# A change to a kernel

A Trainium2 kernel in raw Bass. Each change is traced through the code before it is run; then its result is given, and at the end why.

## The inputs

From the reference program:

~~~python
D_MODEL = 1024
BATCH = 1
SEQ = 512
DEPTH = 2
CHUNK = 64
N_META = 16
D_FF = 2816
N_BRANCH = 3
BRANCH_W = 512
RW_HEADS = 8
RW_HEAD = 64
RW_LORA_W = 64
RW_LORA_A = 64
RW_LORA_G = 128
RW_COLS = 3 * BRANCH_W + RW_LORA_W + RW_LORA_A + RW_LORA_G
RW_GN_EPS = 64e-5
ML_HEADS = 4
ML_HEAD = 128
ML_CONV = 4
ML_CHUNK = 64
ML_COLS = 4 * BRANCH_W + 2 * ML_HEADS
DSA_HEADS = 8
DSA_HEAD = 64
DSA_LATENT = 128
IDX_HEADS = 8
IDX_HEAD = 64
TOPK_MAX = 256
QBLOCK = 128
DSA_COLS = BRANCH_W + DSA_LATENT + IDX_HEADS * IDX_HEAD + IDX_HEAD + IDX_HEADS
GATE_COLS = N_BRANCH * D_MODEL
N_IN = RW_COLS + ML_COLS + DSA_COLS + GATE_COLS
NORM_EPS = 1e-6
kernel_name = "hybrid_rwkv7_mlstm_dsa_macaron_encoder"
_drawn_inputs = setup_inputs
def setup_inputs(seed: int = 0) -> dict:
    key = jax.random.key(seed)
    ks = iter(jax.random.split(key, 32))
    f32 = jnp.float32
    def nrm(shape, scale):
        return jax.random.normal(next(ks), shape, f32) * scale
    return {
        "x": nrm((BATCH, SEQ, D_MODEL), 1.0),
        "meta_tokens": nrm((N_META, D_MODEL), 1.0),
        "norm_gain": 1.0 + nrm((DEPTH, 6, D_MODEL), 0.02),
        "ffn_w_in": nrm((DEPTH, 2, D_MODEL, 2 * D_FF), D_MODEL ** -0.5),
        "ffn_w_out": nrm((DEPTH, 2, D_FF, D_MODEL), D_FF ** -0.5),
        "w_in": nrm((DEPTH, D_MODEL, N_IN), D_MODEL ** -0.5),
        "rw_mu": jax.random.uniform(next(ks), (DEPTH, RW_COLS), f32),
        "rw_w0": jnp.linspace(-6.5, -1.5, BRANCH_W, dtype=f32) + nrm((DEPTH, BRANCH_W), 0.1),
        "rw_w_up": nrm((DEPTH, RW_LORA_W, BRANCH_W), RW_LORA_W ** -0.5),
        "rw_a0": nrm((DEPTH, BRANCH_W), 0.1),
        "rw_a_up": nrm((DEPTH, RW_LORA_A, BRANCH_W), RW_LORA_A ** -0.5),
        "rw_g_up": nrm((DEPTH, RW_LORA_G, BRANCH_W), RW_LORA_G ** -0.5),
        "rw_k_k": 0.85 + nrm((DEPTH, BRANCH_W), 0.02),
        "rw_k_a": 1.0 + nrm((DEPTH, BRANCH_W), 0.02),
        "rw_r_k": nrm((DEPTH, RW_HEADS, RW_HEAD), 0.1),
        "rw_gn_gain": 1.0 + nrm((DEPTH, BRANCH_W), 0.02),
        "rw_gn_bias": nrm((DEPTH, BRANCH_W), 0.02),
        "ml_conv_w": nrm((DEPTH, ML_CONV, 2 * BRANCH_W), ML_CONV ** -0.5),
        "ml_conv_b": nrm((DEPTH, 2 * BRANCH_W), 0.02),
        "ml_i_bias": nrm((DEPTH, ML_HEADS), 0.1),
        "ml_f_bias": jnp.linspace(3.0, 6.0, ML_HEADS, dtype=f32) + nrm((DEPTH, ML_HEADS), 0.1),
        "ml_norm_gain": 1.0 + nrm((DEPTH, BRANCH_W), 0.02),
        "dsa_kv_norm": 1.0 + nrm((DEPTH, DSA_LATENT), 0.02),
        "dsa_w_uk": nrm((DEPTH, DSA_HEADS, DSA_HEAD, DSA_LATENT), DSA_HEAD ** -0.5),
        "dsa_w_uv": nrm((DEPTH, DSA_HEADS, DSA_LATENT, DSA_HEAD), DSA_LATENT ** -0.5),
        "w_branch": nrm((DEPTH, N_BRANCH, BRANCH_W, D_MODEL), BRANCH_W ** -0.5),
        "w_out": nrm((DEPTH, D_MODEL, D_MODEL), D_MODEL ** -0.5),
    }
def setup_inputs(seed=0):
    import zlib
    import numpy as np
    out = dict(_drawn_inputs(seed))
    spreads = {}
    factors = {'rw_k_k': 3.073,
     'rw_gn_gain': 2.938,
     'ml_conv_b': 2.812,
     'ml_i_bias': 64.0,
     'ml_norm_gain': 2.836,
     'dsa_kv_norm': 3.766}
    for name, (base, spread) in spreads.items():
        noise = np.random.default_rng([zlib.crc32(name.encode()), seed]).standard_normal(out[name].shape)
        drawn = base * np.exp(spread * noise) if base else spread * noise
        out[name] = __import__('jax').numpy.asarray(drawn.astype(out[name].dtype))
    for name, factor in factors.items():
        out[name] = (out[name] * factor).astype(out[name].dtype)
    return out
~~~

## The kernel

This version passes the check below. Parts that the changes do not touch are left out, as marked.

~~~python
import math
from contextlib import ExitStack
import numpy as np
import concourse.bass as bass
from concourse import mybir
F32 = mybir.dt.float32
F32R = mybir.dt.float32r
ALU = mybir.AluOpType
ACT = mybir.ActivationFunctionType
AX = mybir.AxisListType.X
ds = bass.ds
P = 128
# ... lines 13 to 26 left out
CH = 64
NG = -(-T // CH)
NFULL = T // CH
# ... lines 30 to 35 left out
T_R, T_K, T_V, T_WA, T_G = 0, 4, 8, 12, 13
# ... lines 37 to 42 left out
ST_ = [(s, min(P, T - s)) for s in range(0, T, P)]
# ... lines 44 to 60 left out
        self.start, self.per = self.n, per
# ... lines 62 to 66 left out
def build_program(nc, x, meta_tokens, norm_gain, ffn_w_in, ffn_w_out, w_in, rw_mu, rw_w0, rw_w_up,
# ... lines 68 to 71 left out
    with ctx:
# ... lines 73 to 77 left out
        def S(name):
            if name not in named:
                if len(named) == len(signals):
                    signals.append(sem(f"signal{len(signals)}"))
                named[name] = signals[len(named)]
            return named[name]
# ... lines 84 to 86 left out
        PS = ctx.enter_context(nc.psum_tensor("PS", [P, 8, 512], F32))
# ... lines 88 to 92 left out
        ident = sb(ctx, "ident", [P, P])
# ... lines 94 to 96 left out
        eye2 = sb(ctx, "eye2", [P, 64])
# ... lines 98 to 125 left out
        def token_sums(src, weights, nw):
            for m in range(4):
                for j, (t0, n) in enumerate(ST_):
                    c = 4 * nw * j + nw * m
                    last = nc.tensor.matmul(PS[0:n, 0, c:c + nw], src(m)[:, t0:t0 + n], weights, start=True, stop=True)
# ... lines 131 to 136 left out
        def token_spread(lhs, m):
            for j, (t0, n) in enumerate(ST_):
                last = nc.tensor.matmul(spread(m)[:, t0:t0 + n], lhs(j)[0:n], ident[0:n, 0:n], start=True, stop=True)
            return last
        def token_square_sums(bank, src, first, last):
            for j, (t0, n) in enumerate(ST_):
                ins = nc.tensor.matmul(PS[0:n, bank, 64 * j:64 * j + 64], src[:, t0:t0 + n], ones[:, 0:64],
# ... lines 144 to 153 left out
        class Params:
# ... lines 155 to 157 left out
            def load(self, sp, l):
# ... lines 159 to 165 left out
                for src in (rw_mu, rw_w0, rw_a0, rw_k_k, rw_k_a, None, rw_gn_gain, rw_gn_bias,
                            ml_norm_gain, dsa_kv_norm):
                    if src is None:
# ... lines 169 to 171 left out
                        continue
                    n = src.shape[-1] // P
                    sp.dma_start(pb[at:at + n, :], src[ds(l, 1)].rearrange("a (k p) -> (a k) p", p=P)
# ... lines 175 to 177 left out
            def turn(self, pe, bank):
                pe.wait_ge(S("params_come"), 13 * 16)
                nc.tensor.transpose(bank[:, 0:G_MU], self.pa[0:G_MU, :], ident[0:G_MU, 0:G_MU])
                n = G_END - G_MU
                nc.tensor.transpose(bank[:, G_MU:G_END], self.pb[0:n, :], ident[0:n, 0:n]
# ... lines 183 to 186 left out
        def phase_start(st):
            xt = sb(st, "xt", [P, 5, D_MODEL])
            firstp = Params(st)
            with nc.Block() as block:
# ... lines 191 to 197 left out
                def _(g):
                    own = Chain(g, pool_own)
                    own(g.memset(ident[:], 0.0))
                    own(g.affine_select(out=ident[:], in_=ident[:], compare_op=ALU.not_equal, fill=1.0,
                                        base=0, pattern=[[-1, P]], channel_multiplier=1))
                    g.sem_inc(S("ident"), 1)
                    g.memset(ones[:], 1.0).then_inc(S("ones_set"), 1)
                    own(g.memset(half_ones[:], 0.0))
                    for b in (0, 64):
                        own(g.memset(half_ones[b:b + 64, b:b + 64], 1.0))
                        own(g.tensor_copy(eye2[b:b + 64, :], ident[b:b + 64, b:b + 64]))
# ... lines 209 to 211 left out
                    for kind, (value, step, base, blocks) in enumerate((
# ... lines 213 to 231 left out
                def _(pe):
                    pe.wait_ge(S("ident"), 1)
                    for j, (t0, n) in enumerate(QT):
                        pe.wait_ge(S(f"tokens_come{j}"), 16)
                        for q in range(2):
                            if j >= 4:
                                pe.wait_ge(S("h_out"), 2 * (j - 4) + q + 1)
                            for f in range(4):
                                c = (4 * q + f) * P
                                last = nc.tensor.transpose(PS[:, 2 * (j % 4) + q, f * P:f * P + n],
                                                           xt[0:n, j, c:c + P], ident[0:n, 0:n])
# ... lines 243 to 250 left out
                def _(v):
                    nc.vector.memset(fo[:], 0.0).then_inc(dve_own, 1)
                    nc.vector.memset(ssq[:], 0.0).then_inc(dve_own, 1)
                    for j, (t0, n) in enumerate(QT):
# ... lines 255 to 259 left out
        class Lead:
# ... lines 261 to 272 left out
            def scalar(self, act, between=None):
# ... lines 274 to 279 left out
                for k in range(KD):
                    act.wait_ge(S("h_new"), k + 1)
                    if self.later:
                        nc.scalar.activation(uh[:, k], h[:, k], ACT.Copy, scale=self.gain(k)).then_inc(S("u_high"), 1)
# ... lines 284 to 291 left out
                else:
                    self.root(act, 1)
                    for k in range(KD):
                        act.wait_ge(S("normed"), k + 1)
                        nc.scalar.activation(uh[:, k], self.ring[k % 4], ACT.Copy).then_inc(S("u_high"), 1)
                        if between:
                            between(act, k)
            def spread_out(self, pe, x):
                pe.wait_ge(S("rsqrt"), x + 1)
                for j, (t0, n) in enumerate(ST_):
                    last = nc.tensor.matmul(self.spread[:, t0:t0 + n],
                                            self.rq[0:n, x, j:j + 1].broadcast_to([n, P]), ident[0:n, 0:n],
# ... lines 304 to 323 left out
            def factor(self, v, own, x):
                full = len(ST_) - 1
                m = ST_[full][1]
                rq = self.rq[:, x]
                sums = PS[:, self.bank if x else POST_BANK]
                nc.vector.tensor_scalar(rq[:, 0:full], sums[:, 0:64 * full:64], 1.0 / D_MODEL, EPS, ALU.mult, ALU.add)
                own(nc.vector.tensor_scalar(rq[0:m, full:full + 1], sums[0:m, 64 * full:64 * full + 1], 1.0 / D_MODEL,
# ... lines 331 to 386 left out
        class Out:
# ... lines 388 to 393 left out
            def put(self, act, m, ready):
# ... lines 395 to 402 left out
                nc.scalar.activation(cut.of(fo[:, m]), ps, ACT.Copy, scale=self.gs[:, m:m + 1]
# ... lines 404 to 414 left out
        def phase_ffn(hh, hl, l, which, pre, gain, cut):
            with ExitStack() as st:
# ... lines 417 to 430 left out
                with nc.Block() as block:
                    @block.sync
                    def _(sp):
                        def load(n, r, src):
                            sp.wait_ge(S("split"), n + 1)
                            sp.sem_inc(S("asked"), 1)
                            sp.dma_start(W[:, r, 0:src.shape[1]], src).then_inc(landed[r], 16)
                        sp.sem_inc(S("split"), R)
                        for n, (t, k0) in enumerate(first):
# ... lines 440 to 524 left out
                    def _(act):
                        def high(n, turn, r, nk):
# ... lines 527 to 529 left out
                            nc.scalar.activation(WH[:, r, 0:nk], W[:, r, 0:nk], ACT.Copy).then_inc(S("high"), 1)
# ... lines 531 to 592 left out
        def phase_merge(gates, vg, y0, y_of, mh, ml, ring, l, gain, cut, st):
# ... lines 594 to 612 left out
            at_unit = {u: i for i, u in enumerate(units)}
            gate_ps = lambda n: PS[:, 2 * (n % 2):2 * (n % 2) + cut.a, 0:cut.n]
            branch_ps = lambda q: PS[:, 4 + 2 * (q % 2):4 + 2 * (q % 2) + cut.a, 0:cut.n]
            NG = 2 * KD - EARLY
            done = S("unit_done")
            out = Out(st, gain, 1.0, done, cut)
            with nc.Block() as block:
                @block.sync
                def _(sp):
                    for u, (kind, s, m, k0) in enumerate(units):
                        if u < R:
                            continue
                        if u >= 2 * R:
                            sp.wait_ge(S("split"), u - 2 * R + 1)
                        src = (wb[:, 4 * s:4 * s + 4, m * P:(m + 1) * P] if kind == "b" else
                               wo[:, k0:k0 + 4, m * P:(m + 1) * P] if kind == "o" else
                               wv[:, k0:k0 + 4, C_GATE + s * D_MODEL + m * P:C_GATE + s * D_MODEL + (m + 1) * P])
                        sp.dma_start(W[:, u % R], src).then_inc(landed[u % R], 16)
# ... lines 631 to 637 left out
                def _(act):
                    def high(u):
                        act.wait_ge(landed[u % R], 16 * (u // R))
                        act.wait_ge(done, u - R + 1)
                        nc.scalar.activation(WH[:, u % R], W[:, u % R], ACT.Copy).then_inc(S("high"), 1)
                    def y_high(s, k):
                        if s == 2:
                            act.wait_ge(done, at_unit["b", 0, KD - 1, 0] + 1)
                        nc.scalar.activation(high_of[s][:, k, cut.t0:T], y_of[s][:, k, cut.t0:T], ACT.Copy
# ... lines 647 to 652 left out
                    for u in range(NU + R):
# ... lines 654 to 660 left out
                        if u < R:
                            continue
# ... lines 663 to 670 left out
                def _(pe):
                    for u, (kind, s, m, k0) in enumerate(units):
# ... lines 673 to 740 left out
        def phase_end(st):
            ot = sb(st, "ot", [P, 4, D_MODEL])
            with nc.Block() as block:
                @block.tensor
                def _(pe):
                    for j in range(4):
                        for q in range(2):
# ... lines 748 to 750 left out
                            for f in range(4):
                                last = nc.tensor.transpose(PS[:, n % 4, f * P:(f + 1) * P],
                                                           h[:, 4 * q + f, N_META + j * P:N_META + (j + 1) * P],
                                                           ident[:])
# ... lines 755 to 767 left out
        def phase_rwkv(pj, pj_dsa, tok, y_of, l, st):
            s1, s2, s3, s4 = (sb(st, f"rw_s{i}", [P, 4, T]) for i in range(4))
# ... lines 770 to 782 left out
            per_parity = half_ones[:].rearrange("p (a b) -> p a b", b=64)[:, :, 0]
            r_, k_, v_ = pj[:, T_R:T_R + 4], pj[:, T_K:T_K + 4], pj[:, T_V:T_V + 4]
            yb, a_, kh = y_of
            fl = lambda t: t.rearrange("p a n -> p (a n)")
            col = lambda c, m: prm[:, c + m:c + m + 1]
            bank2 = lambda m: PS[:, 2 * m:2 * m + 2, 0:H2]
            spread2 = lambda m: PS[:, 2 * (m % 2):2 * (m % 2) + 2, 0:H2]
            b_, p_, c_ = k_, a_, s4
# ... lines 791 to 796 stand in the diff
            lead = Lead(early, [s4[:, 0], s4[:, 1]], G_NORM + 2 * KD, (0, 2, 6), True)
            ORDER = (T_WA,) + tuple(range(T_K, T_K + 4)) + (T_G,) + tuple(range(T_R, T_R + 4)) + tuple(
                range(T_V, T_V + 4))
            nrw = len(ORDER)
            columns = [((0, P * t, P),) for t in ORDER] + [((0, C_DSA + P * t, P),) for t in range(9)] + [
                ((0, C_KIDX, 72), (72, C_IG, 8))]
            dense = Dense(early, w_in[ds(l, 1)].rearrange("a (k p) n -> p (a k) n", p=P), columns, None, (4, 6, 2, 0) + (4, 6) * 10,
# ... lines 804 to 806 left out
            with nc.Block() as block:
                @block.sync
                def _(sp):
                    for u in range(dense.RING):
                        dense.load(sp, u)
                    for dst, src in ((lora[0:64], rw_w_up), (lora[64:P], rw_a_up), (gup[:], rw_g_up)):
                        sp.dma_start(dst, src[ds(l, 1)].rearrange("a k n -> (a k) n")).then_inc(loaded, 16)
# ... lines 814 to 819 left out
                def _(g):
                    for u in range(8):
                        dense.low(g, u)
                    g.memset(s3[:], 1.0).then_inc(S("starts"), 1)
                    g.wait_ge(S("starts"), 1)
                    g.memset(full(s3)[:, :, :, 0:1], 0.0)
                    g.memset(s3[:, :, NFULL * CH:NFULL * CH + 1], 0.0).then_inc(S("starts"), 1)
# ... lines 827 to 829 left out
                def _(v):
# ... lines 831 to 837 left out
                    def scaled(i):
                        v.wait_ge(S("d_unit"), max(4, dense.per * (i + 1)))
                        t, n = i - nrw, P if i - nrw < 9 else 80
                        if i < nrw:
# ... lines 842 to 849 left out
                    def mix(i):
# ... lines 851 to 856 left out
                        v.sem_inc(S("mixed"), 1)
                    mix(0)
                    for m in range(4):
                        mix(1 + m)
                        nc.vector.tensor_scalar(kh[:, m], k_[:, m], col(G_KK, m), None, ALU.mult
# ... lines 862 to 866 left out
                    own(nc.vector.tensor_tensor_scan(fl(s2[:]), fl(s3[:]), fl(s1[:]), 0.0, ALU.mult, ALU.add))
                    mix(7)
                    nc.vector.tensor_tensor(s1[:], s2[:], s1[:], ALU.subtract).then_inc(S("logs"), 1)
# ... lines 870 to 876 left out
                    for m in range(4):
                        mix(10 + m)
                        v.wait_ge(S("kappa_spread"), m + 1)
                        own(nc.vector.tensor_tensor(halves(kh[:, m]), halves(kh[:, m]), spread2(m), ALU.mult))
# ... lines 881 to 887 left out
                    scaled(nrw)
                    own(nc.vector.tensor_tensor(c_[:], k_, s3[:], ALU.mult))
                    own(nc.vector.tensor_tensor(a_, a_, kh, ALU.mult))
                    scaled(nrw + 1)
                    own(nc.vector.tensor_tensor(b_, a_, s3[:], ALU.mult))
                    own(nc.vector.tensor_tensor(p_, kh, s1[:], ALU.mult))
                    v.sem_inc(S("kh_used"), 1)
                    scaled(nrw + 2)
# ... lines 896 to 908 stand in the diff
                    v.wait_ge(S("small_turned"), 1)
                    nc.vector.tensor_copy(tok[0:N_META, 0], PS[0:N_META, 0, 0:16])
                    own(nc.vector.tensor_copy(tok[:, 1:5], PS[:, 0, 16:80].rearrange("p (j c) -> p j c", c=16)))
                @block.scalar
                def _(act):
                    def sigmoid(i):
                        act.wait_ge(S("lora"), i + 1)
                        m = i % 4
                        dst, c = (s1[:, m], G_W0) if i < 4 else (a_[:, m], G_A0)
                        nc.scalar.activation(halves(dst), slot(i), ACT.Sigmoid, bias=col(c, m)
                                             ).then_inc(S("sigmoid"), 1)
                    def decay(dst, src, scale):
                        nc.scalar.activation(dst, src, ACT.Exp, scale=scale).then_inc(S("decays"), 1)
                    def copied(i):
                        t = ORDER[i]
                        act.wait_ge(S("d_out"), i + 1)
                        nc.scalar.activation(pj[:, t], raw[:, i % RAW], ACT.Copy, scale=omm[:, t:t + 1]
                                             ).then_inc(S("copied"), 1)
                    def after(given):
                        if given % KD == 0 and given <= KD * nrw:
# ... lines 929 to 939 left out
                    act.wait_ge(S("mixed"), 1)
                    nc.scalar.activation(th[64:P], pj[64:P, T_WA], ACT.Copy)
# ... lines 942 to 957 left out
                    act.wait_ge(S("mixed"), 6)
# ... lines 959 to 961 left out
                    nc.scalar.activation(s4[:], kh, ACT.Square).then_inc(S("kappa_squares"), 1)
# ... lines 963 to 965 left out
                    decay(s3[:], s2[:], -DECAY)
                    after(76)
                    decay(s1[:], s1[:], DECAY)
                    after(80)
                    act.wait_ge(S("decays"), 1)
                    decay(s2[:], s2[:], DECAY)
                    after(84)
                    act.wait_ge(S("kappa_recip"), 1)
# ... lines 974 to 979 stand in the diff
                def _(pe):
                    def lora_up(i):
                        b, m = 64 * (i // 4), i % 4
                        if i >= 2:
                            pe.wait_ge(S("sigmoid"), i - 1)
                        for a in range(2):
                            last = nc.tensor.matmul(slot(i)[:, a], lora[b:b + 64, m * P:(m + 1) * P],
                                                    th[b:b + 64, a * H2:(a + 1) * H2], start=True, stop=True)
                        last.then_inc(S("lora"), 1)
                    def spread_out(m):
# ... lines 990 to 992 left out
                        for j, (t0, n) in enumerate(ST_):
                            for a0, a1, b in ((t0, min(t0 + n, H2), 0), (max(t0, H2), t0 + n, 1)):
                                if a0 < a1:
                                    last = nc.tensor.matmul(slot(m)[:, b, a0 - b * H2:a1 - b * H2], wide[0:n, m, j],
                                                            ident[0:n, a0 - t0:a1 - t0], start=True, stop=True)
# ... lines 998 to 1022 left out
                    for j, (t0, n) in enumerate(QT):
                        last = nc.tensor.transpose(PS[0:n, 0, 16 * j:16 * j + 16], small[64:80, t0:t0 + n],
                                                   ident[64:80, 64:80])
# ... lines 1026 to 1031 left out
            tk = sb(rec, "tk", [P, 2, 3, 4, 64])
# ... lines 1033 to 1038 left out
            V, BT, CT = range(3)
            READ, WITHIN, OF_KEYS = range(3)
            LEN = [min(CH, T - g * CH) for g in range(NG)]
            tok = lambda g: slice(g * CH, g * CH + LEN[g])
            rows = lambda q, n: slice(64 * q, 64 * q + n)
            PAIR = ((0, 1), (2, 3))
            near_ps = PS[:, 0].rearrange("p (m k n) -> p m k n", m=4, k=2)
            reach_ps = lambda m, k: PS[:, 2 + m // 2, 192 * (m % 2) + 64 * k:192 * (m % 2) + 64 * k + 64]
# ... lines 1047 to 1053 stand in the diff
                def _(v):
                    tt = nc.vector.tensor_tensor
                    nc.vector.memset(state[:, 0], 0.0).then_inc(S("state"), 1)
                    for g in range(NG + 1):
                        p = g - 1
                        if g < NG:
                            v.wait_ge(S("near_made"), g + 1)
# ... lines 1061 to 1066 left out
                            tt(za[:], near[:, :, 0], eye2[:].unsqueeze(1).broadcast_to([P, 4, 64]), ALU.add).then_inc(S("first_factor"), 1)
# ... lines 1068 to 1077 left out
                        if g and LEN[p] == CH:
# ... lines 1079 to 1085 left out
                        if g and LEN[p] == CH:
# ... lines 1087 to 1097 left out
                        if g < NG:
# ... lines 1099 to 1101 left out
                            if LEN[g] == CH:
# ... lines 1103 to 1105 left out
                def _(act):
                    copy = lambda dst, src: nc.scalar.activation(dst, src, ACT.Copy)
                    for g in range(NG + 1):
                        p = g - 1
                        if g:
                            act.wait_ge(S("read"), g)
                            copy(xr[:], rps).then_inc(S("xr"), 1)
                            act.wait_ge(S("x0_made"), g)
                            copy(x0[:], xps).then_inc(S("x0"), 1)
                        if g < NG:
                            for a in range(2):
# ... lines 1117 to 1124 stand in the diff
                            last.then_inc(S("eighth"), 1)
                        if 0 < g <= KD:
                            act.wait_ge(S("u_scaled"), g)
                            nc.scalar.activation(normed[:], normed[:], ACT.Copy, scale=lead.gain(g - 1)
                                                 ).then_inc(S("u_normed"), 1)
                            act.wait_ge(S("u_normed"), g)
                            copy(uh[:, g - 1], normed[:]).then_inc(S("u_high"), 1)
                        if g < NG and LEN[g] == CH:
                            for a in range(2):
                                act.wait_ge(S("carry_made"), 2 * g + a + 1)
                                copy(carry[:, 2 * a:2 * a + 2], pair_ps(a)).then_inc(S("carry"), 1)
                        if g:
                            act.wait_ge(S("y_made"), g)
                            n = LEN[p]
                            copy(yb[:, :, p * CH:p * CH + n], yps[:, :, 0:n]).then_inc(S("y_out"), 1)
                @block.gpsimd
                def _(g_):
                    for g in range(NG):
# ... lines 1143 to 1146 left out
                        if g + 1 < NG:
                            end = (g + 1) * CH
# ... lines 1149 to 1156 left out
                def _(pe):
                    def mm(dst, lhs, rhs, start=True, stop=True):
                        return nc.tensor.matmul(dst, lhs, rhs, start=start, stop=stop, skip_group_check=True)
                    def grams(g, dst, mm_, kinds):
                        n = LEN[g]
                        for m in mm_:
                            for k, (lhs, rhs) in enumerate(kinds):
                                for q in range(2):
                                    last = mm(dst(m, k)[rows(q, n), 0:n], lhs[rows(q, 64), m, tok(g)],
                                              rhs[rows(q, 64), m, tok(g)])
                        return last
                    def product(dst, lhs, rhs, n, cols):
                        for q in range(2):
                            last = mm(dst[rows(q, n), 0:cols], lhs[rows(q, n), 0:n], rhs[rows(q, n), 0:cols])
                        return last
                    def near_grams(g):
                        if g:
                            pe.wait_ge(S("tokens"), g)
                        grams(g, lambda m, k: near_ps[:, m, k], range(4), ((b_, p_), (p_, b_))
                              ).then_inc(S("near_made"), 1)
                    def read(p):
                        n, s = LEN[p], p % 2
                        pe.wait_ge(S("reach"), p + 1)
                        pe.wait_ge(S("tokens"), p + 1)
                        for m in range(4):
                            for q in range(2):
                                mm(rps[rows(q, n), m], reach[rows(q, n), s, m, READ, 0:n], tk[rows(q, n), s, V, m],
                                   start=m == 0, stop=False)
                        pe.wait_ge(S("state"), p + 1)
                        for m in range(4):
                            for q in range(2):
                                last = mm(rps[rows(q, n), m], p_[rows(q, 64), m, tok(p)], state[rows(q, 64), s, m],
                                          start=False)
                        last.then_inc(S("read"), 1)
                    def reach_grams(g):
                        if g >= 2:
                            pe.wait_ge(S("y_out"), g - 1)
                        grams(g, reach_ps, range(4), ((c_, p_), (b_, r_), (c_, r_))).then_inc(S("reach_made"), 1)
                    def first_solution(p):
# ... lines 1196 to 1199 left out
                        for m in range(4):
                            last = product(xps[:, m], inv[:, m], xr[:, m], LEN[p], 64)
                        last.then_inc(S("x0_made"), 1)
                    def squares(g):
                        n = LEN[g]
# ... lines 1205 to 1212 left out
                    def second_solution(p):
                        pe.wait_ge(S("carry2"), p + 1)
                        pe.wait_ge(S("x0"), p + 1)
                        for m in range(4):
                            last = product(xps[:, m], carry2[:, m], x0[:, m], CH, 64)
                        last.then_inc(S("doubled"), 1)
                    def fourths(g):
                        n = LEN[g]
# ... lines 1221 to 1228 left out
                                last = product(zps[:, m], n2[:, m, 0], za[:, m], n, n)
                            last.then_inc(S("fourth_made"), 1)
                    def third_solution(p):
                        pe.wait_ge(S("x1"), p + 1)
                        for m in range(4):
                            last = product(xps[:, m], carry[:, m, 0], x1[:, m], CH, 64)
                        last.then_inc(S("solved"), 1)
# ... lines 1236 to 1245 stand in the diff
                        pe.wait_ge(S("second_factor"), g + 1)
                        for a in range(2):
                            pe.wait_ge(S("fourth"), 2 * g + a + 1)
                            for m in PAIR[a]:
                                product(nps(m, 0), n4[:, m, 1], n4[:, m, 0], n, n)
                                last = product(zps[:, m], n4[:, m, 0], zb[:, m], n, n)
                        last.then_inc(S("eighth_made"), 1)
                    def solution(p):
                        return x2 if LEN[p] == CH else x0
                    def new_state(p):
# ... lines 1256 to 1258 left out
                        for m in range(4):
                            for q in range(2):
                                mm(sps[rows(q, 64), m], tk[rows(q, CH), s, CT, m], tk[rows(q, CH), s, V, m],
                                   start=m == 0, stop=False)
                            for q in range(2):
                                last = mm(sps[rows(q, 64), m], tk[rows(q, CH), s, BT, m], u[rows(q, CH), m], start=False)
                        last.then_inc(S("state_made"), 1)
                    def inverses(g):
                        pe.wait_ge(S("eighth"), g + 1)
                        pe.wait_ge(S("third_factor"), g + 1)
                        for m in range(4):
                            last = product(zps[:, m], n8[:, m], za[:, m], LEN[g], LEN[g])
                        last.then_inc(S("inverse_made"), 1)
                    def outputs(p, a):
                        n, s, u = LEN[p], p % 2, solution(p)
                        for m in PAIR[a]:
                            for q in range(2):
                                mm(yps[rows(q, 64), m, 0:n], tk[rows(q, n), s, V, m],
                                   reach[rows(q, n), s, m, OF_KEYS, 0:n], start=m == 0, stop=False)
                            for q in range(2):
                                mm(yps[rows(q, 64), m, 0:n], u[rows(q, n), m], reach[rows(q, n), s, m, WITHIN, 0:n],
                                   start=False, stop=False)
                            for q in range(2):
                                last = mm(yps[rows(q, 64), m, 0:n], state[rows(q, 64), s, m], r_[rows(q, 64), m, tok(p)],
                                          start=False)
                        return last
                    def carries(g, a):
                        pe.wait_ge(S("inverse"), g + 1)
                        for m in PAIR[a]:
                            product(nps(m, 0), below[:, m], inv[:, m], CH, CH)
                            last = product(nps(m, 1), inv[:, m], below[:, m], CH, CH)
                        last.then_inc(S("carry_made"), 1)
                    def double_carries(g):
                        for a in range(2):
                            pe.wait_ge(S("carry"), 2 * g + a + 1)
                            for m in PAIR[a]:
                                last = product(zps[:, m], carry[:, m, 1], carry[:, m, 0], CH, CH)
                        last.then_inc(S("carry2_made"), 1)
                    for g in range(NG + 1):
                        p, makes, steps = g - 1, g < NG, g > 0
                        whole, was_whole = makes and LEN[g] == CH, steps and LEN[p] == CH
# ... lines 1300 to 1335 left out
            with nc.Block() as block:
# ... lines 1337 to 1340 left out
                def _(v):
                    own = Chain(v, dve_own)
                    stt = nc.vector.scalar_tensor_tensor
                    def bonus_terms(m):
                        stt(out=s2[:, m], in0=r_[:, m], scalar=col(G_RK, m), in1=c_[:, m],
                            op0=ALU.mult, op1=ALU.mult).then_inc(S("bonus_terms"), 1)
                    def bonus_out(m):
                        v.wait_ge(S("bonus"), m + 1)
                        nc.vector.tensor_tensor(halves(s1[:, m]), pair(B_PAIR[m]), halves(v_[:, m]), ALU.mult
# ... lines 1350 to 1354 left out
                    def joined(m):
                        v.wait_ge(S("scaled"), m + 1)
                        v.wait_ge(S("bonus_out"), m + 1)
                        stt(out=y[:, m], in0=y[:, m], scalar=col(G_GG, m), in1=s1[:, m], op0=ALU.mult, op1=ALU.add
# ... lines 1359 to 1387 left out
                def _(act):
                    for m in range(4):
                        act.wait_ge(S("centred"), m + 1)
                        nc.scalar.activation(s3[:, m], y[:, m], ACT.Square).then_inc(S("y_squares"), 1)
# ... lines 1392 to 1394 left out
                def _(pe):
                    def sums(src, weights, q, name):
                        for a in range(2):
                            last = nc.tensor.matmul(pair(q)[:, a], weights, src[:, a * H2:(a + 1) * H2],
                                                    start=True, stop=True)
                        last.then_inc(S(name), 1)
                    def squares(m):
                        pe.wait_ge(S("y_squares"), m + 1)
                        for j, (t0, n) in enumerate(ST_):
                            c = 8 * j + 2 * m
                            last = nc.tensor.matmul(PS[0:n, 0, c:c + 2], s3[:, m, t0:t0 + n], per_parity,
# ... lines 1406 to 1410 left out
                    def spread_out(m):
                        for j, (t0, n) in enumerate(ST_):
                            for b in range(2):
                                c = 8 * j + 2 * m + b
                                last = nc.tensor.matmul(spread(S_PAIR[m])[64 * b:64 * b + 64, t0:t0 + n],
                                                        rq[0:n, c:c + 1].broadcast_to([n, 64]), ident[0:n, 0:n],
# ... lines 1417 to 1442 left out
        class Dense:
# ... lines 1444 to 1485 left out
            def high(self, act, u):
# ... lines 1487 to 1490 left out
                nc.scalar.activation(self.WH[:, r], self.W[:, r], ACT.Copy).then_inc(S("d_high"), 1)
# ... lines 1492 to 1550 left out
        def phase_dsa(pj, tok, of_ml, y_of, l, st):
# ... lines 1552 to 1569 left out
            put = lambda act, t, ps: nc.scalar.activation(
                halves(of_ml[t] if t < 16 else pj[Q0 + t - 16]), ps, ACT.Copy)
# ... lines 1572 to 1587 left out
            with nc.Block() as block:
# ... lines 1589 to 1598 left out
                def _(pe):
# ... lines 1600 to 1621 left out
                    def turn(j, hd):
# ... lines 1623 to 1627 left out
                        for m in list(range(1, j + 1)) + [0]:
# ... lines 1629 to 1632 left out
                            last = nc.tensor.transpose(dst, lg[0:n, e % 3, k0:k0 + kn], ident[0:n, 0:n])
# ... lines 1634 to 1666 left out
                    for j, (t0, n) in enumerate(QT):
# ... lines 1668 to 1673 left out
                    for j, (t0, n) in enumerate(QT):
# ... lines 1675 to 1694 left out
                def _(act):
# ... lines 1696 to 1710 left out
                    def probabilities(j, hd):
# ... lines 1712 to 1715 left out
                        nc.scalar.activation(lg[0:n, q, 0:nk], lg[0:n, q, 0:nk], ACT.Copy, scale=stat[0:n, q, 3:4]
                                             ).then_inc(S("probs"), 1)
                    def turned_out(j, hd):
# ... lines 1719 to 1724 left out
                        if j:
                            nc.scalar.activation(pt[:, q, 1:j + 1, 0:n], PS[:, 4, 0:j * P].rearrange(
                                "p (m n) -> p m n", n=P)[:, :, 0:n], ACT.Copy)
                        nc.scalar.activation(pt[0:N_META, q, 0, 0:n], meta(j)[:, 0:n], ACT.Copy
                                             ).then_inc(S("probs_turned_out"), 1)
                    def values_out(j, a):
                        t0, n = QT[j]
                        act.wait_ge(S("value_made"), j * H // 2 + a + 1)
                        nc.scalar.activation(y_of[2][:, a, t0:t0 + n], PS[:, 5, 0:n], ACT.Copy).then_inc(S("y"), 1)
# ... lines 1734 to 1736 left out
                    for hd in range(H):
                        act.wait_ge(S("qlat_made"), hd + 1)
                        m = hd % 2 + 1
                        nc.scalar.activation(halves(qlat[:, hd]), PS[:, 2 * m:2 * m + 2, 0:H2], ACT.Copy,
# ... lines 1741 to 1744 left out
                    for j, (t0, n) in enumerate(QT):
# ... lines 1746 to 1774 left out
                def _(v):
# ... lines 1776 to 1802 left out
                    for j, (t0, n) in enumerate(QT):
                        own(nc.vector.tensor_scalar(wi[0:n, j], tok[0:n, j, 0:H], 512.0 ** -0.5, None, ALU.mult))
                    own(nc.vector.memset(bias[:, 0, 0:N_META], 0.0))
                    for j, (t0, n) in enumerate(QT):
# ... lines 1807 to 1809 left out
                    for j, (t0, n) in enumerate(QT):
# ... lines 1811 to 1851 left out
        def phase_mlstm(pj, vg, tok, gates, y_of, y0, ring, l, cut, st):
# ... lines 1853 to 1864 left out
            at = sb(st, "at", [P, NS, 4])
# ... lines 1866 to 1875 left out
            put = lambda act, t, ps: nc.scalar.activation(
                cut.of(gates[:, EARLY + t] if t < KD - EARLY else vg[:, t - (KD - EARLY)]), ps, ACT.Copy)
# ... lines 1878 to 1894 left out
            rest = ST_[-1][1]
# ... lines 1896 to 1902 left out
            with nc.Block() as block:
                @block.sync
                def _(sp):
                    for c, src in enumerate((ml_i_bias, ml_f_bias)):
                        sp.dma_start(ibf[:, c:c + 1], src[ds(l, 1)].rearrange("a h -> h a")).then_inc(loaded, 16)
# ... lines 1908 to 1910 left out
                def _(pe):
# ... lines 1912 to 1935 left out
                    def column_sums(dst, src, hd, name):
                        for j, (t0, n) in enumerate(ST_):
                            last = nc.tensor.matmul(dst[0:n, 4 * j + hd:4 * j + hd + 1], src[:, t0:t0 + n],
# ... lines 1939 to 1950 left out
                    def spread_factor(hd):
                        pe.wait_ge(S("factor"), hd + 1)
                        for j, (t0, n) in enumerate(ST_):
                            last = nc.tensor.matmul(flat(H_SPREAD[hd])[:, t0:t0 + n],
                                                    rq[0:n, 4 * j + hd:4 * j + hd + 1].broadcast_to([n, P]),
                                                    ident[0:n, 0:n], start=True, stop=True)
                        last.then_inc(S("h_spread"), 1)
                    for g in range(2):
                        for j, (t0, n) in enumerate(QT):
                            b, c = (1, 0) if j == 4 else (0, t0)
                            last = nc.tensor.transpose(PS[0:4, 2 * g + b, c:c + n], tok[0:n, j, 8 + 4 * g:12 + 4 * g],
                                                       ident[0:n, 0:n])
                    last.then_inc(S("gates_turned"), 1)
                    for j, (t0, n) in enumerate(ST_):
                        if j >= 4:
                            pe.wait_ge(S("v_out"), j - 3)
                        for m in range(4):
                            last = nc.tensor.transpose(PS[0:n, 4 + j % 4, m * P:(m + 1) * P],
                                                       vg[:, m, t0:t0 + n], ident[:])
# ... lines 1970 to 1976 left out
                    for j, (t0, n) in enumerate(ST_):
                        last = nc.tensor.transpose(PS[0:n, 0, 4 * j:4 * j + 4], tmp4[:, t0:t0 + n], ident[0:4, 0:4])
# ... lines 1979 to 1998 left out
                    for j, (t0, n) in enumerate(ST_):
# ... lines 2000 to 2173 left out
                def _(act):
                    own = Chain(act, act_own)
                    def v_out(j):
                        n = ST_[j][1]
                        act.wait_ge(S("v_turned"), j + 1)
                        nc.scalar.activation(vt[0:n, j], PS[0:n, 4 + j % 4, :], ACT.Copy).then_inc(S("v_out"), 1)
# ... lines 2180 to 2198 left out
                    for hd in range(H):
                        act.wait_ge(S("spread"), hd + 1)
                        nc.scalar.activation(halves(nmb[:, hd]), pair(SPREAD[hd]), ACT.Copy).then_inc(S("spread_out"), 1)
# ... lines 2202 to 2205 left out
                    def first_out(hd):
                        act.wait_ge(S("summed"), NS * hd + 1)
                        nc.scalar.activation(hy[:, hd, 0:P], OUT_FIRST, ACT.Copy).then_inc(S("first_out"), 1)
                    def sums_out(hd):
                        act.wait_ge(S("summed"), NS * (hd + 1))
                        nc.scalar.activation(hy[:, hd, P:T], value_out(hd, P, T), ACT.Copy).then_inc(S("sums_out"), 1)
# ... lines 2212 to 2218 left out
                    for e, (hd, i) in enumerate(steps):
# ... lines 2220 to 2223 left out
                        if i == 1:
# ... lines 2225 to 2227 left out
                            nc.scalar.activation(weights_of[hd % 2], ss[:, (e - 1) % 2], ACT.Copy).then_inc(S("weights"), 1)
# ... lines 2229 to 2249 left out
        for l in range(DEPTH):
# ... lines 2251 to 2257 left out
            with ExitStack() as outer:
                y_dsa = sb(outer, "y_dsa", [P, 4, T])
                y_of = (fo[:, 0:4], fo[:, 4:8], y_dsa[:])
                tok = sb(outer, "tok", [P, 5, 16], side="right")
# ... lines 2262 to 2312 left out
~~~

## The check

Each version is built for the chip and then run in the instruction-level simulator with its race detector on. The run must end, and the outputs must be finite and agree with the reference within bounds. A version can fail by a data race, a semaphore race, a deadlock, NaN or inf, wrong values, a read of memory that it has not written, or a refusal by the build. The simulator fills memory that was never written with NaN and refuses most reads of bytes that still belong to an earlier tile.

## Change 1, to the kernel above

~~~diff
--- before.py
+++ after.py
@@ -791,6 +791,10 @@
             rest = slice(NFULL * CH, T)
             def full(t):
                 return t[:, :, 0:NFULL * CH].rearrange("p a (c t) -> p a c t", t=CH)
+            def chunked(t):
+                return (fl(t)[:, 0:4 * NFULL * CH].rearrange("p (c a t) -> p a c t", a=4, t=CH),
+                        fl(t)[:, 4 * NFULL * CH:].rearrange("p (a t) -> p a t", a=4))
+            v_c, bt_c, ct_c = kh, s1[:], s3[:]
             omm = sb(early, "omm", [P, 14])
             raw = fo[:, 0:4]
             RAW = 4
@@ -896,13 +900,15 @@
                     own(nc.vector.tensor_tensor(r_, r_, s2[:], ALU.mult))
                     ends = full(s2)[:, :, :, CH - 1:CH].broadcast_to([P, 4, NFULL, CH])
                     last_end = s2[:, :, T - 1:T].broadcast_to([P, 4, T - NFULL * CH])
-                    nc.vector.tensor_tensor(full(s3), full(c_), ends, ALU.mult)
-                    nc.vector.tensor_tensor(s3[:, :, rest], c_[:, :, rest], last_end, ALU.mult)
+                    to, to_rest = chunked(ct_c)
+                    nc.vector.tensor_tensor(to, full(c_), ends, ALU.mult)
+                    nc.vector.tensor_tensor(to_rest, c_[:, :, rest], last_end, ALU.mult)
                     scaled(nrw + 3)
+                    to, to_rest = chunked(bt_c)
                     for m in range(4):
-                        nc.vector.scalar_tensor_tensor(out=full(s1)[:, m], in0=full(b_)[:, m], scalar=-1.0,
+                        nc.vector.scalar_tensor_tensor(out=to[:, m], in0=full(b_)[:, m], scalar=-1.0,
                                                        in1=ends[:, m], op0=ALU.mult, op1=ALU.mult)
-                    own(nc.vector.scalar_tensor_tensor(out=s1[:, :, rest], in0=b_[:, :, rest], scalar=-1.0,
+                    own(nc.vector.scalar_tensor_tensor(out=to_rest, in0=b_[:, :, rest], scalar=-1.0,
                                                        in1=last_end, op0=ALU.mult, op1=ALU.mult))
                     for i in range(nrw + 4, dense.tiles):
                         scaled(i)
@@ -974,6 +980,11 @@
                     nc.scalar.activation(rq[:], rq[:], ACT.Sqrt).then_inc(S("kappa_rsqrt"), 1)
                     for given in range(88, 152, 4):
                         after(given)
+                    act.wait_ge(S("kh_used"), 1)
+                    act.wait_ge(S("mixed"), nrw)
+                    to, to_rest = chunked(v_c)
+                    nc.scalar.activation(to, full(v_), ACT.Copy)
+                    nc.scalar.activation(to_rest, v_[:, :, rest], ACT.Copy)
                     for given in range(152, 196, 4):
                         after(given)
                 @block.tensor
@@ -1047,7 +1058,7 @@
             nps = lambda m, k: PS[:, 5 + m // 2, 128 * (m % 2) + 64 * k:128 * (m % 2) + 64 * k + 64]
             quarters = lambda bank, half=0: PS[:, bank, 256 * half:256 * half + 256].rearrange("p (m n) -> p m n", m=4)
             pair_ps = lambda a: PS[:, 5 + a, 0:256].rearrange("p (m k n) -> p m k n", m=2, k=2)
-            turned_ps = (quarters(0, 0), quarters(0, 1), quarters(1))
+            turned_ps = PS[:, 0:2].rearrange("p a b -> p (a b)")[:, 0:768].rearrange("p (k a n) -> p k a n", k=3, a=2)
             rps, sps, yps, xps, zps = quarters(1), quarters(2), quarters(3), quarters(4), quarters(7)
             with nc.Block() as block:
                 @block.vector
@@ -1117,8 +1128,11 @@
                                 act.wait_ge(S("fourth_made"), 2 * g + a + 1)
                                 copy(n4[:, 2 * a:2 * a + 2], pair_ps(a)).then_inc(S("fourth"), 1)
                             act.wait_ge(S("turned"), g + 1)
-                            copy(tk[:, g % 2, V:BT + 1].rearrange("p k m n -> p (k m n)"), PS[:, 0])
-                            copy(tk[:, g % 2, CT], turned_ps[CT]).then_inc(S("tokens"), 1)
+                            for b in range(2):
+                                for q in range(2):
+                                    last = copy(tk[rows(q, LEN[g]), g % 2].rearrange("p k (a b) n -> p b k a n", b=2)[:, b],
+                                                turned_ps[rows(b, LEN[g]), :, :, 64 * q:64 * q + 64])
+                            last.then_inc(S("tokens"), 1)
                             act.wait_ge(S("eighth_made"), g + 1)
                             for a in range(2):
                                 last = copy(n8[:, 2 * a:2 * a + 2], pair_ps(a)[:, :, 0])
@@ -1236,10 +1250,15 @@
                     def turns(g):
                         pe.wait_ge(S("below"), g + 1)
                         n = LEN[g]
-                        for dst, src in zip(turned_ps, (v_, s1, s3)):
-                            for m in range(4):
-                                for q in range(2):
-                                    last = mm(dst[rows(q, n), m], src[rows(q, 64), m, tok(g)], eye2[rows(q, 64)])
+                        for k, src in enumerate((v_c, bt_c, ct_c)):
+                            for a in range(2):
+                                x = fl(src)[:, 4 * g * CH + 2 * a * n:4 * g * CH + 2 * a * n + 2 * n]
+                                if n == CH:
+                                    last = nc.tensor.transpose(turned_ps[:, k, a], x, ident[:])
+                                    continue
+                                for q, b in ((0, 0), (1, 1), (1, 0), (0, 1)):
+                                    last = mm(turned_ps[rows(b, n), k, a, 64 * q:64 * q + 64],
+                                              x[rows(q, 64), n * b:n * b + n], eye2[rows(q, 64)])
                         last.then_inc(S("turned"), 1)
                     def eighths(g):
                         n = LEN[g]
~~~

### Trace

1. Hunks, in order.
   - H1 adds `chunked(t)`, two views of `fl(t)`, and the names `v_c, bt_c, ct_c = kh, s1[:], s3[:]`.
   - H2: DVE writes the two end-decayed products into s3 and s1 through those views.
   - H3: ACT gains `wait_ge(S("kh_used"), 1)`, `wait_ge(S("mixed"), nrw)` and two Copies from `v_` (pj) into kh, between `after(148)` and `after(152)`.
   - H4: `turned_ps` becomes one [P,3,2,128] view over PS banks 0 and 1.
   - H5: four ACT copies replace two for tk, with one `tokens` increment.
   - H6: `turns` uses full transposes for whole chunks and 64-row matmuls for the short one.

2. Layout. T = 528, CH = 64, NFULL = 8, NG = 9, and the short chunk has 16 tokens. The first view covers columns 0:2048 as (c a t), so element (a, c, t) sits at 256c + 64a + t. The second covers 2048:2112 as (a t), at 2048 + 16a + t. Together they fill all 4·528 = 2112 columns, with none named twice and none missed.

3. Do H2's shapes agree? `to` is [P,4,8,64], as are `full(c_)` and `ends`; `to_rest` is [P,4,16], matching `last_end`. Strides 64/256/1 are three free dims, the same number the broadcast operand `ends` already needs. For m = 2, `to[:, m]` is [P,8,64], like `full(b_)[:, m]`.

4. Does the permuted write overlap an input still to be read? The s3 writes read c_ (s4) and s2. The last printed reads of s3 are those into c_ and b_, both wrapped in `own`. The s1 writes read b_ (k_) and s2, and s1 was last read for `p_`, also under `own`. Writes for different m land on disjoint 64-column pieces. Nothing there reads s1 or s3 in the old layout.

5. H3, is v_ final? ORDER has 1+4+1+4+4 = 14 entries, so nrw = 14. V tiles are entries 10 to 13, mixed by `mix(10 + m)`, each ending in `v.sem_inc(S("mixed"), 1)`. A count of 14 means all four are mixed, provided the body in the left-out lines completes its write before that increment.

6. H3, is kh free? Its readers are the ACT Square (same engine, earlier), the in-place scaling by `spread2(m)`, `a_ * kh`, and `own(... p_, kh, s1[:] ...)`, followed by `v.sem_inc(S("kh_used"), 1)`. The wait therefore puts the ACT write after the last printed use. Another user of kh after that signal could only be in left-out lines; the printed ones show none until `phase_dsa` writes `y_of[2]`.

7. H3, can ACT wait for ever? `kh_used` sits behind `scaled(nrw + 1)`, i = 15, needing `d_unit` for 16 tiles. At 8 k-steps a tile that is 128 steps. ACT has already run `after(given)` to 148 when it stops. The next tile, `scaled(nrw + 2)`, is behind the increment. `mixed` = 14 comes earlier still on DVE. The helper bodies are left out, but the printed counts leave 20 steps of margin and no cycle appears.

8. Are the kh copies visible to PE? They carry no increment. PE reads kh only in the later `nc.Block()`, and ACT has further instructions after them. The Trainium skill says the ScalarE queue is strict FIFO. What exactly the block boundary waits for is unprinted; the first block's results, such as s1 and s3, reach PE across that same boundary.

9. H4 banks. k = 0 is columns 0:256 and k = 1 is 256:512 of bank 0; k = 2 is 0:256 of bank 1. Those are exactly the old `quarters(0, 0)`, `quarters(0, 1)`, `quarters(1)`. Every [128]-column output stays inside one bank. near_ps (bank 0) and rps (bank 1) overlap it as before, and `near_grams` and `read` still wait on `tokens`.

10. H6, g = 0, a = 1: x is columns 128:256, m = 2 and 3 of chunk 0. The transpose puts token t of m = 2a + b on partition 64b + t, and channel 64q + d in column 64q + d. For g = 7, a = 0, x is 1792:1920, chunk 7's m = 0, 1. Input, identity and output are all 128 by 128 fp32, so the transpose is legal into PSUM.

11. H6, g = 8, n = 16: the start is 4·8·64 + 32a = 2048 + 32a, width 32. That matches `to_rest`, and `x[rows(q,64), 16b:16b+16]` is m = 2a + b. The matmul against `eye2[rows(q,64)]` gives [16,64] on partitions 64b onward, columns 64q onward, the same placement as step 10.

12. H5: for q, b the destination `"p k (a b) n -> p b k a n"[:, b]` selects m = 2a + b on rows 64q. The source is rows 64b, columns 64q:64q+64, shape [n,3,2,64] on both sides. So tk[64q + t, k, m, d] equals src[64q + d, m, t], which is what `read`, `new_state` and `outputs` expect. All four pairs cover tk's live rows once.

13. For b ≠ q ACT reads at partition 64 and writes at 0, or the reverse. Is that legal? Each operand carries its own start address, and both starts are quadrant boundaries. The Trainium skill describes an operand as a start address plus steps with a single channel count, which does not tie output to input partitions. PSUM to SBUF fp32 is allowed for ScalarE.

14. For g = 8 only 16 rows per half are copied. The consumers use `rows(q, n)` with n = LEN[p] = 16, and `new_state` works on rows of CH, for whole chunks. Neither the unwritten PSUM rows nor stale tk rows are touched by printed readers.

15. Accumulation: every turn write has start=True or is a transpose and stands alone, so a cleared `has_written` bit costs nothing. In `read`, only m = 0 has start=True, then adds follow in one uninterrupted run per bank. `turns` cannot fall within that function.

16. Row tiles at g = 8. (q,b) = (0,0) and (1,0) both write quadrant 0 of one bank from row groups 0 and 64. The Trainium skill (PSUM) warns that two TensorE writes from different row tiles into one bank × quadrant collide if simultaneous. The sequence is (0,0), (1,1), (1,0), (0,1), then (0,0) of the next a. Neighbours share either a row group or no quadrant. (1,0) must queue behind (1,1) on its row group, and (1,1) starts no earlier than (0,0) and is the same length. Likewise the next (0,0) queues behind (0,1), issued after (1,0). Matmuls start and complete in program order, so overlap is avoided by the order, though no semaphore states it. A residual risk remains if the detector demands one.

17. Semaphores: `turned` and `tokens` still rise once per g, on the last instruction of an in-order engine. The `tokens` increment sits on the last of four copies, so PE's next write to banks 0 and 1 follows all the reads.

18. Weighing. Layout, transposition and copy indices agree for whole and short chunks, and counts are unchanged. The riskiest new access is the crossed row-tile matmul at g = 8, closed by `for q, b in ((0, 0), (1, 1), (1, 0), (0, 1))`. Next is kh's reuse, closed by `act.wait_ge(S("kh_used"), 1)`. The forecast is a pass, with a PSUM conflict or an unseen user of kh as the remainder.

Verdict before the run: it passes the check (chance of passing: 75 in 100).

### Result

The version failed with a data race.

~~~text
PsumBankConflict: PSUM bank conflict (core 0): PE WRITE(PS) and the earlier PE WRITE(PS) both use PSUM bank 0, partitions 0-31, and nothing orders them: the earlier instruction is PE instruction #6279 and engine PE is only synchronized with PE instructions through #6246. PSUM collision: two Tensor Engine matmuls from different row tiles (stationary operands at SBUF partitions 0 and 64, tiling mode 64x32) write the same PSUM bank quadrant (partitions 0-15 and 0-15) without ordering. The PE array runs different row tiles of one tiling mode concurrently; on trn2 this is NRT error 1004 (PSUM_COLLISION) at 4 or more fp32 columns per matmul and silently wrong sums at 1-2 columns.
Prior Instruction I-7563 :  PE Matmult wait:S[signal3]>=9 out=[dt.float32@PS_set:[[4096, 16], [1, 64]]] in=[dt.float32@eye2_1_set:[[64, 64], [1, 64]], dt.float32@y_dsa_1_set+2048:[[2112, 64], [1, 16]]] start_tensor_calc=True stop_tensor_calc=True tile_size=(64, 32) tile_position=(0, 0) 
Current Instruction I-7565 :  PE Matmult out=[dt.float32@PS_set+64:[[4096, 16], [1, 64]]] in=[dt.float32@eye2_1_set+4096:[[64, 64], [1, 64]], dt.float32@y_dsa_1_set+137216:[[2112, 64], [1, 16]]] start_tensor_calc=True stop_tensor_calc=True tile_size=(64, 32) tile_position=(64, 0) 
~~~

## Trying a fix

Step 16 names the pair but wrongly lets issue order settle it. At `g` = 8, `n` = 16, the prior I-7563 is `q, b` = (0, 0): stationary operand at partition 0, output partitions 0-15, column 0. The current I-7565 is (1, 0): operand at partition 64 (137216 = 64·2112 + 2048), the same output partitions, column 64. Different row tiles of mode 64x32 run concurrently, and queue order does not order their writes to one bank quadrant. The crossed loop over `q, b` in `turns` brought this in, for every `k` and `a`; the old code kept input and output halves equal. A repair must write each output quadrant from one row tile. Contracting all 128 rows with `ident` does so for all three sources and keeps the layout that the copies read.

~~~diff
--- before.py
+++ after.py
@@ -1257,7 +1257,6 @@
                                     last = nc.tensor.transpose(turned_ps[:, k, a], x, ident[:])
                                     continue
-                                for q, b in ((0, 0), (1, 1), (1, 0), (0, 1)):
-                                    last = mm(turned_ps[rows(b, n), k, a, 64 * q:64 * q + 64],
-                                              x[rows(q, 64), n * b:n * b + n], eye2[rows(q, 64)])
+                                for b in range(2):
+                                    last = mm(turned_ps[rows(b, n), k, a], x[:, n * b:n * b + n], ident[:])
                         last.then_inc(S("turned"), 1)
                     def eighths(g):
~~~

Each short-chunk matmul now spans all 128 rows, so no second row tile exists; `b` = 0 and 1 write different quadrants. Output row 64b + t, column 64q + d still receives `x[64q + d, n * b + t]`, and 128 fp32 columns stay inside one bank. The `turned` increment is unchanged. The remaining risk is a later fault hidden by this one, such as the crossed-partition copies at `g` = 8 or a left-out user of `kh`. Chance of passing: 86 in 100.

The patched version passed the check.

The run confirms that one 128-row tile per short-chunk matmul removes the conflict and keeps the copies' layout; the patched version was not run on a chip. It cures the fault. "A repair must write each output quadrant from one row tile" is too strong: explicit synchronisation would do too. The new copies were not tested alone. In `grams`, `product`, `read`, `new_state` and `outputs` each row tile `q` writes only its own output half, so the printed part of that block shows no other loop with the fault.

## Why change 1 failed

The message gives the rule: different row tiles of one tiling mode must not write one bank × quadrant unordered. The (1, 1) and (0, 1) matmuls met likewise on partitions 64-79. Before the change, `dst[rows(q, n), m]` kept row tile q on its own output half. A chip can meet the fault too: the message gives error 1004 at 4 or more fp32 columns per matmul, and these have 64.

The trace in hindsight. Step 16 closed the right pair with "(1,0) must queue behind (1,1) on its row group". It was assumed that a shared row group serialises. With n = 16 the tiles are 64x32; (1,1) outputs at partition 64 and (1,0) at partition 0, so they use different column tiles and share no sub-array. The Trainium skill (TensorE) has matmuls on different tiles running concurrently, starting about 4 ns apart. The trace's "start and complete in program order" fixes the sequence and does not stop overlap, so (1,0) can still write while (0,0) does.

The step also quoted the PSUM warning, admitted that "no semaphore states it", and let a timing argument stand in for synchronisation that the page leaves to software. Listing position and output quadrant for the four pairs would have shown both clashes. Step 18 then named the crossed loop itself as the closing line. Steps 11 and 12, on the short chunk's layout and the copies, hold; the patched version rests on them.

To carry over. When small matmuls are rearranged so that the stationary operand's start partition and the output's start partition vary independently, tabulate row tile against bank × quadrant for each one. Writes from different row tiles of one tiling mode into one bank × quadrant need explicit synchronisation, whatever issue order or a shared row group with a matmul in between suggests; otherwise use one row tile, or separate banks or quadrants.
